# Reordering of the recurrent slots: early key/value turn, later output gate, and a separate stage for the full-width spread of the level-16 inverse

A Trainium2 kernel in raw Bass, reviewed for correctness before it was run.

## The reference

~~~python
import math
import jax, jax.numpy as jnp
from jax import lax
import numpy as np
D_MODEL = 1024
BATCH = 1
SEQ = 1024
DEPTH = 1
N_META = 16
D_MIX = D_MODEL
EPS = 1e-6
N_ATTN_HEADS = 8
ATTN_HEAD_DIM = 64
D_ATTN = N_ATTN_HEADS * ATTN_HEAD_DIM
Q_RANK = 256
KV_RANK = 128
N_IDX_HEADS = 4
IDX_DIM = 64
TOPK_MAX = 256
Q_BLOCK = 128
N_REL_BUCKETS = 32
REL_MAX_DIST = 128
N_GDN_HEADS = 4
GDN_HEAD_DIM = 128
D_GDN = N_GDN_HEADS * GDN_HEAD_DIM
CONV_WIDTH = 4
CHUNK = 64
IN_PROJ_SPLITS = (Q_RANK, KV_RANK, IDX_DIM, N_IDX_HEADS, D_ATTN, D_GDN, D_GDN, D_GDN, D_GDN, N_GDN_HEADS, N_GDN_HEADS)
D_IN_PROJ = Q_RANK + KV_RANK + IDX_DIM + N_IDX_HEADS + D_ATTN + 4 * D_GDN + 2 * N_GDN_HEADS
kernel_name = "hybrid_dsa_gdn_parallel_heads"
def _split_last(a, sizes):
    outs, start = [], 0
    for s in sizes:
        outs.append(a[..., start:start + s])
        start += s
    return outs
def _rms_norm(x, gain):
    xf = x.astype(jnp.float32)
    y = xf * lax.rsqrt(jnp.mean(xf * xf, axis=-1, keepdims=True) + EPS)
    return (y * gain.astype(jnp.float32)).astype(x.dtype)
def _l2_norm(x):
    return x * lax.rsqrt(jnp.sum(x * x, axis=-1, keepdims=True) + EPS)
def _pad_seq(a, before, after):
    widths = [(0, 0)] * a.ndim
    widths[1] = (before, after)
    return jnp.pad(a, widths)
def _t5_bucket(dist):
    n = jnp.maximum(dist, 0)
    max_exact = N_REL_BUCKETS // 2
    nf = jnp.maximum(n, 1).astype(jnp.float32)
    large = max_exact + (jnp.log(nf / max_exact) / math.log(REL_MAX_DIST / max_exact)
                         * (N_REL_BUCKETS - max_exact)).astype(jnp.int32)
    large = jnp.minimum(large, N_REL_BUCKETS - 1)
    return jnp.where(n < max_exact, n, large)
def _dsa_mixer(c_q, c_kv, k_idx, w_idx, g_cq, g_ckv, w_uq, w_ukv, w_q_idx, g_qn, g_kn, rel_table, topk):
    B, T, _ = c_q.shape
    cq = _rms_norm(c_q, g_cq)
    ckv = _rms_norm(c_kv, g_ckv)
    q = _rms_norm((cq @ w_uq).reshape(B, T, N_ATTN_HEADS, ATTN_HEAD_DIM), g_qn)
    k_lin, v = _split_last(ckv @ w_ukv, (D_ATTN, D_ATTN))
    k = _rms_norm(k_lin.reshape(B, T, N_ATTN_HEADS, ATTN_HEAD_DIM), g_kn)
    v = v.reshape(B, T, N_ATTN_HEADS, ATTN_HEAD_DIM)
    q_idx = (cq @ w_q_idx).reshape(B, T, N_IDX_HEADS, IDX_DIM)
    w_idx = w_idx * (N_IDX_HEADS ** -0.5)
    n_blk = -(-T // Q_BLOCK)
    Tp = n_blk * Q_BLOCK
    pad = Tp - T
    q_p, qi_p, wi_p = _pad_seq(q, 0, pad), _pad_seq(q_idx, 0, pad), _pad_seq(w_idx, 0, pad)
    k_p, v_p, ki_p = _pad_seq(k, 0, pad), _pad_seq(v, 0, pad), _pad_seq(k_idx, 0, pad)
    key_pos = jnp.arange(Tp, dtype=jnp.int32)
    scale = ATTN_HEAD_DIM ** -0.5
    def to_blocks(a):
        return jnp.moveaxis(a.reshape((B, n_blk, Q_BLOCK) + a.shape[2:]), 1, 0)
    def one_block(args):
        qb, qib, wb, t0 = args
        q_pos = t0 + jnp.arange(Q_BLOCK, dtype=jnp.int32)
        causal = key_pos[None, :] <= q_pos[:, None]
        idx_logits = jnp.einsum('bqhd,bsd->bqhs', qib, ki_p) * (IDX_DIM ** -0.5)
        idx_score = jnp.einsum('bqh,bqhs->bqs', wb, jax.nn.relu(idx_logits)).astype(jnp.float32)
        idx_score = jnp.where(causal[None], idx_score, -jnp.inf)
        _, sel = lax.top_k(idx_score, topk)
        valid = sel <= q_pos[None, :, None]
        kg = jax.vmap(lambda a, i: a[i])(k_p, sel)
        vg = jax.vmap(lambda a, i: a[i])(v_p, sel)
        bias = rel_table[_t5_bucket(q_pos[None, :, None] - sel)]
        logits = (jnp.einsum('bqhd,bqkhd->bqhk', qb, kg).astype(jnp.float32) * scale
                  + jnp.moveaxis(bias, -1, 2).astype(jnp.float32))
        logits = jnp.where(valid[:, :, None, :], logits, -jnp.inf)
        p = jax.nn.softmax(logits, axis=-1).astype(vg.dtype)
        return jnp.einsum('bqhk,bqkhd->bqhd', p, vg)
    t0s = jnp.arange(n_blk, dtype=jnp.int32) * Q_BLOCK
    out = lax.map(one_block, (to_blocks(q_p), to_blocks(qi_p), to_blocks(wi_p), t0s))
    return jnp.moveaxis(out, 0, 1).reshape(B, Tp, D_ATTN)[:, :T]
def _gdn_mixer(q, k, v, z, b, a, conv_w, a_log, dt_bias, g_out, n_front):
    B, T, _ = q.shape
    f32 = jnp.float32
    H, d = N_GDN_HEADS, GDN_HEAD_DIM
    qkv = jnp.concatenate([q, k, v], axis=-1).astype(f32)
    qkv = lax.conv_general_dilated(qkv, conv_w.astype(f32)[:, None, :], window_strides=(1,),
                                   padding=[(CONV_WIDTH - 1, 0)], dimension_numbers=('NWC', 'WIO', 'NWC'),
                                   feature_group_count=3 * D_GDN)
    qkv = jax.nn.silu(qkv)
    qc, kc, vc = _split_last(qkv, (D_GDN, D_GDN, D_GDN))
    qc = _l2_norm(qc.reshape(B, T, H, d)) * (d ** -0.5)
    kc = _l2_norm(kc.reshape(B, T, H, d))
    vc = vc.reshape(B, T, H, d)
    beta = jax.nn.sigmoid(b.astype(f32))
    g = -jnp.exp(a_log.astype(f32)) * jax.nn.softplus(a.astype(f32) + dt_bias.astype(f32))
    qc, kc, vc, beta, g = (_pad_seq(t, n_front, 0) for t in (qc, kc, vc, beta, g))
    Tc = T + n_front
    N = Tc // CHUNK
    def chunks4(t):
        return t.reshape(B, N, CHUNK, H, d).transpose(0, 3, 1, 2, 4)
    def chunks3(t):
        return t.reshape(B, N, CHUNK, H).transpose(0, 3, 1, 2)
    qc, kc, vc = chunks4(qc), chunks4(kc), chunks4(vc)
    beta, g = chunks3(beta), chunks3(g)
    decay = jnp.cumsum(g, axis=-1)
    tri = jnp.tril(jnp.ones((CHUNK, CHUNK), dtype=bool))
    strict = jnp.tril(jnp.ones((CHUNK, CHUNK), dtype=bool), -1)
    gamma = jnp.exp(jnp.where(tri, decay[..., :, None] - decay[..., None, :], -jnp.inf))
    kb = kc * beta[..., None]
    amat = jnp.eye(CHUNK, dtype=f32) + jnp.where(strict, jnp.einsum('bhncd,bhnsd->bhncs', kb, kc) * gamma, 0.0)
    u = lax.linalg.triangular_solve(amat, vc * beta[..., None], left_side=True, lower=True, unit_diagonal=True)
    w = lax.linalg.triangular_solve(amat, kb * jnp.exp(decay)[..., None], left_side=True, lower=True,
                                    unit_diagonal=True)
    aqk = jnp.where(tri, jnp.einsum('bhncd,bhnsd->bhncs', qc, kc) * gamma, 0.0)
    q_dec = qc * jnp.exp(decay)[..., None]
    k_dec = kc * jnp.exp(decay[..., -1:] - decay)[..., None]
    chunk_decay = jnp.exp(decay[..., -1])
    def step(S, xs):
        u_i, w_i, qd_i, kd_i, aqk_i, cd_i = xs
        v_new = u_i - jnp.einsum('bhcd,bhde->bhce', w_i, S)
        o = jnp.einsum('bhcd,bhde->bhce', qd_i, S) + jnp.einsum('bhcs,bhse->bhce', aqk_i, v_new)
        S = S * cd_i[..., None, None] + jnp.einsum('bhcd,bhce->bhde', kd_i, v_new)
        return S, o
    xs = tuple(jnp.moveaxis(t, 2, 0) for t in (u, w, q_dec, k_dec, aqk, chunk_decay))
    S0 = jnp.zeros((B, H, d, d), f32)
    _, o = lax.scan(step, S0, xs)
    o = o.transpose(1, 0, 3, 2, 4).reshape(B, Tc, H, d)[:, n_front:]
    o = _rms_norm(o, g_out) * jax.nn.silu(z.astype(f32).reshape(B, T, H, d))
    return o.reshape(B, T, D_GDN)
def _hybrid_layer(h, norm_gain, w_in, cq_norm_gain, ckv_norm_gain, w_uq, w_ukv, w_q_idx, q_norm_gain,
                  k_norm_gain, conv_w, a_log, dt_bias, gdn_norm_gain, w_out, rel_table, topk):
    hn = _rms_norm(h, norm_gain)
    proj = hn @ w_in
    (c_q, c_kv, k_idx, w_idx, z_attn, q_g, k_g, v_g, z_g, b_g, a_g) = _split_last(proj, IN_PROJ_SPLITS)
    o_attn = _dsa_mixer(c_q, c_kv, k_idx, w_idx, cq_norm_gain, ckv_norm_gain, w_uq, w_ukv, w_q_idx,
                        q_norm_gain, k_norm_gain, rel_table, topk) * jax.nn.silu(z_attn)
    o_gdn = _gdn_mixer(q_g, k_g, v_g, z_g, b_g, a_g, conv_w, a_log, dt_bias, gdn_norm_gain,
                       (-N_META) % CHUNK).astype(h.dtype)
    y = jnp.concatenate([o_attn.astype(h.dtype), o_gdn], axis=-1) @ w_out
    return h + y
def setup_inputs(seed: int = 0) -> dict:
    key = jax.random.key(seed)
    ks = jax.random.split(key, 20)
    nrm = jax.random.normal
    x = nrm(ks[0], (BATCH, SEQ, D_MODEL), jnp.float32)
    meta_tokens = nrm(ks[1], (N_META, D_MODEL), jnp.float32)
    rel_bias_table = 0.5 * nrm(ks[2], (N_REL_BUCKETS, N_ATTN_HEADS), jnp.float32)
    norm_gain = 1.0 + 0.02 * nrm(ks[3], (DEPTH, D_MODEL), jnp.float32)
    w_in = nrm(ks[4], (DEPTH, D_MODEL, D_IN_PROJ), jnp.float32) * D_MODEL ** -0.5
    cq_norm_gain = 1.0 + 0.02 * nrm(ks[5], (DEPTH, Q_RANK), jnp.float32)
    ckv_norm_gain = 1.0 + 0.02 * nrm(ks[6], (DEPTH, KV_RANK), jnp.float32)
    w_uq = nrm(ks[7], (DEPTH, Q_RANK, D_ATTN), jnp.float32) * Q_RANK ** -0.5
    w_ukv = nrm(ks[8], (DEPTH, KV_RANK, 2 * D_ATTN), jnp.float32) * KV_RANK ** -0.5
    w_q_idx = nrm(ks[9], (DEPTH, Q_RANK, N_IDX_HEADS * IDX_DIM), jnp.float32) * Q_RANK ** -0.5
    q_norm_gain = 1.0 + 0.02 * nrm(ks[10], (DEPTH, ATTN_HEAD_DIM), jnp.float32)
    k_norm_gain = 1.0 + 0.02 * nrm(ks[11], (DEPTH, ATTN_HEAD_DIM), jnp.float32)
    conv_w = nrm(ks[12], (DEPTH, CONV_WIDTH, 3 * D_GDN), jnp.float32) * CONV_WIDTH ** -0.5
    a_log = jnp.log(jax.random.uniform(ks[13], (DEPTH, N_GDN_HEADS), jnp.float32, minval=1.0, maxval=16.0))
    dt = jnp.exp(jax.random.uniform(ks[14], (DEPTH, N_GDN_HEADS), jnp.float32,
                                    minval=math.log(1e-3), maxval=math.log(1e-1)))
    dt_bias = dt + jnp.log(-jnp.expm1(-dt))
    gdn_norm_gain = 1.0 + 0.02 * nrm(ks[15], (DEPTH, GDN_HEAD_DIM), jnp.float32)
    w_out = nrm(ks[16], (DEPTH, D_MIX, D_MODEL), jnp.float32) * D_MIX ** -0.5
    return {"x": x, "meta_tokens": meta_tokens, "rel_bias_table": rel_bias_table, "norm_gain": norm_gain,
            "w_in": w_in, "cq_norm_gain": cq_norm_gain, "ckv_norm_gain": ckv_norm_gain, "w_uq": w_uq,
            "w_ukv": w_ukv, "w_q_idx": w_q_idx, "q_norm_gain": q_norm_gain, "k_norm_gain": k_norm_gain,
            "conv_w": conv_w, "a_log": a_log, "dt_bias": dt_bias, "gdn_norm_gain": gdn_norm_gain,
            "w_out": w_out}
def reference(x, meta_tokens, rel_bias_table, norm_gain, w_in, cq_norm_gain, ckv_norm_gain, w_uq, w_ukv,
              w_q_idx, q_norm_gain, k_norm_gain, conv_w, a_log, dt_bias, gdn_norm_gain, w_out):
    B, S, _ = x.shape
    topk = min(TOPK_MAX, S // 4)
    meta = jnp.broadcast_to(meta_tokens[None].astype(x.dtype), (B, N_META, D_MODEL))
    h = jnp.concatenate([meta, x], axis=1)
    for l in range(DEPTH):
        h = _hybrid_layer(h, norm_gain[l], w_in[l], cq_norm_gain[l], ckv_norm_gain[l], w_uq[l], w_ukv[l],
                          w_q_idx[l], q_norm_gain[l], k_norm_gain[l], conv_w[l], a_log[l], dt_bias[l],
                          gdn_norm_gain[l], w_out[l], rel_bias_table, topk)
    return h[:, N_META:]
_drawn_inputs = setup_inputs
def setup_inputs(seed=0):
    import zlib
    import numpy as np
    out = dict(_drawn_inputs(seed))
    spreads = {}
    factors = {'rel_bias_table': 3.254,
     'norm_gain': 4.288,
     'cq_norm_gain': 8.0,
     'ckv_norm_gain': 8.0,
     'q_norm_gain': 8.0,
     'k_norm_gain': 8.0,
     'gdn_norm_gain': 7.46}
    for name, (base, spread) in spreads.items():
        noise = np.random.default_rng([zlib.crc32(name.encode()), seed]).standard_normal(out[name].shape)
        drawn = base * np.exp(spread * noise) if base else spread * noise
        out[name] = __import__('jax').numpy.asarray(drawn.astype(out[name].dtype))
    for name, factor in factors.items():
        out[name] = (out[name] * factor).astype(out[name].dtype)
    return out
~~~

## The kernel before

This version passed the check below.

Parts that the change does not touch are left out, as marked.

~~~python
import math
from contextlib import ExitStack
import concourse.bass as bass
import numpy as np
from concourse import mybir
F32 = mybir.dt.float32
BF16 = mybir.dt.bfloat16
I32 = mybir.dt.int32
ALU = mybir.AluOpType
ACT = mybir.ActivationFunctionType
AX = mybir.AxisListType
D, SEQ, META, EPS = 1024, 1024, 16, 1e-6
T = META + SEQ
HA, DA = 8, 64
HG, DG = 4, 128
HI = 4
TOPK = 256
CONV = 4
NB = SEQ // 128
NT = NB + 1
ROWS = [META] + [128] * NB
OFF = [0] + [META + 128 * i for i in range(NB)]
KEYS = [META + 128 * (i + 1) for i in range(NB)]
SC0 = [sum(KEYS[:i]) for i in range(NB + 1)]
KD = D // 128
NA = 460
CHUNKS = [[(0, 272), (272, 656), (656, 1040)]] * 11 + [[(0, 448), (448, 848), (848, 1040)]]
FILL = -1.0e30
LOWEST = -3.0e38
MASKED = -1.5e38
TOPBITS = 32
N_REL = 32
N_R = 6
SKEW = 383
def rel_onehot():
    dist = np.arange(SKEW, dtype=np.int32)[::-1] - 127
    n = np.maximum(dist, 0)
    nf = np.maximum(n, 1).astype(np.float32)
    large = 16 + (np.log(nf / 16) / math.log(128 / 16) * 16).astype(np.int32)
    bucket = np.where(n < 16, n, np.minimum(large, 31))
    out = np.zeros((N_REL, SKEW), np.float32)
    out[bucket, np.arange(SKEW)] += 1.0
    out[N_REL - 1, :] -= 1.0
    return out
LEVELS = [2, 4, 8, 16, 32, 64]
PACE = 8
def levels(t):
    return LEVELS[:3] if t == 0 else LEVELS
def pre_list(t):
    return ["nat", "kk", "cc"] + [f"{c}{l}" for l in levels(t) for c in "xy"]
JOIN = 12
FIRST = [0, 2] + [JOIN + PACE * k for k in range(NT - 2)]
RECUR = [JOIN + 3, JOIN + 6] + [FIRST[t] + len(pre_list(t)) for t in range(2, NT)]
REC_0 = [(["v"], []), (["os"], []), (["ks"], [])]
REC_AT = [(["v"], []), ([], ["os"]), (["p0"], []), (["g", "p1"], []), (["p2"], ["yt", "ks"]), (["c", "p3"], []),
          (["p4", "p5", "f0"], []), (["p6", "p7", "f1"], [])]
LAST_TILE, BEFORE = NT - 1, NT - 2
RUN_DOWN = [[(LAST_TILE, "x64"), (BEFORE, "p4")], [(LAST_TILE, "y64"), (BEFORE, "p5"), (BEFORE, "f0")],
            [(LAST_TILE, "v"), (BEFORE, "p6")], [(LAST_TILE, "os"), (BEFORE, "p7"), (BEFORE, "f1")],
            [(LAST_TILE, "g"), (LAST_TILE, "p0")], [(LAST_TILE, "yt"), (LAST_TILE, "p1"), (LAST_TILE, "c")]] + [
            [(LAST_TILE, stage)] for stage in ("p2", "p3", "p4", "p5", "f0", "p6", "p7", "f1")]
def stage_at(t, slot):
    k = slot - FIRST[t]
    if t == 0 and k >= 2:
        k = k - 2 if k >= 4 else -1
    stages = pre_list(t)
    return stages[k] if 0 <= k < len(stages) else None
def slot_list():
    slots = []
    for slot in range(FIRST[LAST_TILE] + pre_list(LAST_TILE).index("x64")):
        order = []
        def pre(t):
            stage = stage_at(t, slot)
            if stage:
                order.extend((t, name) for name in (["rb"] if stage == "nat" and t in (0, 2) else []) + [stage])
        def rec(part):
            for t in range(NT):
                k, plan = slot - RECUR[t], REC_AT if t else REC_0
                if 0 <= k < len(plan):
                    for stage in plan[k][part]:
                        if stage == "ks":
                            order.extend([(t + 1, stage)] if t + 1 < NT else [])
                        else:
                            order.append((t, stage))
        older = [t for t in range(NT) if t < 2 or slot - FIRST[t] >= PACE]
        for t in older:
            pre(t)
        rec(0)
        for t in range(NT):
            if t not in older:
                pre(t)
        rec(1)
        order.extend((t, "rb") for t in [1, *range(3, NT)] if FIRST[t] == slot + 1)
        slots.append(order)
    return slots + RUN_DOWN
def pe_steps(t, stage):
    return {"nat": ["kn", "vn"], "os": ["o"] * (t > 0) + ["s"] * (t < NT - 1), "p5": ["out0"], "p7": ["out"],
            "f0": [], "f1": [], "c": [], "g": [], "rb": []}.get(stage, [] if stage[0] == "p" else [stage])
def dve_steps(t, stage):
    if stage[0] == "y" and stage != "yt":
        l = int(stage[1:])
        if l <= 16:
            return [f"tc{l}", f"ttc{l}", f"ttf{l}"] + ["tf16"] * (l == 16)
        return ["tfa", "tfb", "ttfa", "ttf32"] if l == 32 else ["ttf64"]
    return {"nat": ["kdec", "bv"], "rb": ["ga", "gq"], "ks": ["u0", "u1", "u2", "u"],
            "kk": ["at", "aq"], "cc": ["t1", "tc1", "ttc1", "ttf1"], "v": ["vnew"],
            "os": (["s0", "s1", "s2", "s"] if t else ["s"]) if t < NT - 1 else [], "g": ["y0", "y1", "y2", "y"],
            "f0": ["out0"], "f1": ["out"]}.get(stage, [])
def act_steps(t, stage):
    if stage[0] == "x":
        return [stage]
    return {"rb": [f"{g}{h}" for g in ("ga", "gq") for h in range(4)] + (["eq"] if t else []), "c": ["yt"],
            "os": ["so0", "so1", "so2", "so3", "ln", "ro"] if t else []}.get(stage, [])
def pool_steps(t, stage):
    ls = levels(t)
    if stage == "kk":
        return [f"m{l}" for l in ls[:2]]
    if stage[0] == "x":
        k = ls.index(int(stage[1:])) + 2
        return [f"m{ls[k]}"] if k < len(ls) else []
    return {"rb": ["qd"], "v": ["zg"]}.get(stage, []) if t else []
class Steps:
    def __init__(self, order, steps):
        self.value = {}
        for t, stage in order:
            for name in steps(t, stage):
                assert (t, name) not in self.value
                self.value[t, name] = len(self.value) + 1
    def __call__(self, t, name):
        return self.value[t, name]
def hybrid(nc, x, meta, rel, norm_gain, w_in, g_cq, g_ckv, w_uq, w_ukv, w_qi, g_qn, g_kn, conv_w, a_log,
           dt_bias, g_gdn, w_out, onehot, out):
    ctx = ExitStack()
    with ctx:
        def sb(name, shape, dt=F32):
            return ctx.enter_context(nc.sbuf_tensor(name, shape, dt))
        def sem(name):
            return ctx.enter_context(nc.semaphore(name))
        areaH = sb("areaH", [128, KD * T])
        areaW = sb("areaW", [128, 2 * KD * 512])
        areaC = sb("areaC", [128, 12 * (CONV - 1 + T)])
        areaQ = sb("areaQ", [128, 4 * SEQ + 4 * T + NT * 512])
        scores = sb("scores", [128, SC0[NB]])
        tmp = sb("tmp", [128, 2 * T])
        staging = sb("staging", [128, T])
        zst = staging[:, 0:1024].rearrange("p (s n) -> p s n", s=2)
        junk = sb("junk", [128, T], BF16)
        class Area:
            def __init__(self, ap):
                self.ap, self.at = ap, 0
            def take(self, *shape):
                n = int(np.prod(shape))
                v = self.ap[:, self.at:self.at + n]
                self.at += n
                assert self.at <= self.ap.shape[1], (self.at, self.ap.shape)
                if len(shape) == 2:
                    v = v.rearrange("p (a b) -> p a b", a=shape[0])
                if len(shape) == 3:
                    v = v.rearrange("p (a b c) -> p a b c", a=shape[0], b=shape[1])
                return v
        hT = areaH[:, :].rearrange("p (k t) -> p k t", k=KD)
        wslot = areaW[:, :].rearrange("p (s k n) -> p s k n", s=2, k=KD)
        c = Area(areaC)
        xin = c.take(2, D)
        cn = c.take(2, 512)
        qkn = c.take(2, 1024)
        cT = c.take(3, T)
        kiT = c.take(T)
        wuq = c.take(2, 512)
        wukv = c.take(1024)
        wqi = c.take(2, 256)
        qiT = c.ap[:, 0:2 * SEQ].rearrange("p (m t) -> p m t", m=2)
        sq2 = c.ap[:, 0:1024]
        PADT = CONV - 1 + T
# ... lines 175 to 178 left out
        R = areaQ[:, 0:N_R * T].rearrange("p (r t) -> p r t", r=N_R)
        a = Area(areaH)
        L = a.take(6, T)
# ... lines 182 to 199 left out
        def blocks(free, n):
            return [free.pop(0).rearrange("p (h t) -> p h t", h=HG) for _ in range(n)]
        kdec, bv, TTf, aq = (blocks(early, 2) + blocks(middle, 1) + blocks(late, 1) for _ in range(4))
        qd = blocks(late, 1) + blocks(early, 1) + blocks(middle, 1) + blocks(late, 1)
        AT, ATm0, ATm1, Tf, Xf = (blocks(early, 2) for _ in range(5))
        rowb = areaH[:, 6 * T:6 * T + 2048].rearrange("p (s c h t) -> p s c h t", s=2, c=2, h=HG)
        ATm = [ATm0, ATm1]
        compact = [early.pop(0) for _ in range(2)]
        TTc, Tc, Xc = ([b[:, 128 * j:128 * j + 128].rearrange("p (h t) -> p h t", h=HG) for b in compact]
                       for j in range(3))
        vnew, S = blocks(middle, 2)
# ... lines 211 to 255 left out
        ps = ctx.enter_context(nc.psum_tensor("ps", [128, 8, 512], F32))
        pf = ps[:, :, :].rearrange("p b n -> p (b n)")
        row_d = nc.dram_tensor("bias_row_scratch", [HA, SKEW], F32).ap()
        skew_d = nc.dram_tensor("skew_scratch", [HA, 128 * SKEW], F32).ap()
        za_d = nc.dram_tensor("gate_a_scratch", [NB, 128, 4, 128], F32).ap()
        zg_d = nc.dram_tensor("gate_g_scratch", [SEQ, 512], F32).ap()
        rv_d = nc.dram_tensor("row_factor_scratch", [2 * NT * 4, 128], F32).ap()
        oa_d = nc.dram_tensor("attn_scratch", [NB, 128, 512], F32).ap()
# ... lines 264 to 292 left out
        SLOTS = slot_list()
        REST = [entry for slot in SLOTS[JOIN + 3:] for entry in slot]
        ORDER = [entry for slot in SLOTS for entry in slot]
        PE, DV, AC, PO = (Steps(ORDER, f) for f in (pe_steps, dve_steps, act_steps, pool_steps))
        N_CONST, N_DCONST, N_PAR = 22, 3, 16 * 12
# ... lines 298 to 307 left out
        NP = HA * NB // 2
        HP = HA // 2
        LAG = 2
# ... lines 311 to 313 left out
        BLOCK = [4, 7, 6, 5, 3, 2, 1, 0]
        FULL = HP * BLOCK.index(NB - 1)
        GRP = [(p, tiles) for p in range(NP) for tiles in tiles_of(BLOCK[p // HP])]
        G0 = [sum(len(tiles_of(BLOCK[q // HP])) for q in range(p)) for p in range(NP + 1)]
        SQ_TILES = [(0, 4), (4, 7), (7, 9)]
        SQ = [(g, n) for g in range(2) for n in range(3)]
        SQP = 4
        EARLY = HP * (NB - 3)
# ... lines 322 to 348 left out
        RING = ring_steps()
        FLAT = [e for now in RING for e in now]
        AT_RING = {e[:2]: c for c, e in enumerate(FLAT)}
# ... lines 352 to 354 left out
        NARROW = sum(len(now) for now in RING[:EARLY + 3])
# ... lines 356 to 383 left out
        GROUPS = [None, zc, zc + 2048, zc + 512, zc + 1024, zc + 1536]
        WFREE = {2: (s_pA, NT), 3: (s_z, NB), 4: (s_z, 2 * NB), 5: (s_ch, 12)}
        CONV_POOL = 10
# ... lines 387 to 392 left out
        GATES = [(0,)] + [(2 * t - 1, 2 * t) for t in range(1, 7)] + [(13,), (14,), (15,)]
        QBANK = [1, 3, 5, 7]
        NQ = HI // 2 * (NB - 1)
        def index_at(p, par):
            return 2048 * (p % 2) + 1024 * par
        LAST = NB - 1
        TAIL, ROOM = KEYS[LAST] - 1024, KEYS[LAST - 1]
        assert NP + LAG + 1 - EARLY == JOIN + 3
        G_ABS, G_GG, G_DEC = 5, 8, 9
        G_CB, G_ALL = 14, 16
        ctx.enter_context(nc.allow_non_contiguous_dma(reason="gains and conv taps, a few KB, go one to a partition"))
        block = ctx.enter_context(nc.Block())
        @block.sync
        def _(sp):
# ... lines 407 to 463 left out
            def load_rows(t):
                if t >= 2:
                    sp.wait_ge(g_dve, DV(t - 2, "gq"))
                    if t > 2:
                        sp.wait_ge(g_act, AC(t - 2, "eq"))
# ... lines 469 to 526 left out
        def _(pool):
# ... lines 528 to 601 left out
            def recurrent(entries):
                for t, stage in entries:
                    if stage == "rb" and t:
                        pool.wait_ge(g_act, AC(t, "eq"))
                        q = qd[t % 4]
# ... lines 607 to 614 left out
                    if stage[0] == "x":
                        k = levels(t).index(int(stage[1:]))
                        if k + 2 < len(levels(t)):
                            pool.wait_ge(g_pe, PE(t, stage))
                            mask(t, k + 2)
                    if stage == "v" and t:
                        u = t - 1
                        pool.wait_ge(s_zg[u % 2], 16 * (u // 2 + 1))
                        z4 = zG[u % 2].rearrange("p (h d) -> p h d", h=HG)
                        nc.gpsimd.tensor_tensor(z4, z4, all_heads(ggd, 128), ALU.mult).then_inc(g_pool, 1)
            for p in range(NP):
# ... lines 626 to 642 left out
                if p > EARLY:
                    recurrent(SLOTS[p - EARLY - 1])
            for slot in SLOTS[NP - EARLY - 1:JOIN + 3]:
                recurrent(slot)
            recurrent(REST)
        @block.scalar
        def _(act):
            A = nc.scalar.activation
# ... lines 651 to 714 left out
            for n in range(HI * (NB - 1)):
# ... lines 716 to 721 left out
                if n == 7:
                    query(3)
                if n // HI == LAST - 2 and n % 2:
                    relu_rest(n % HI // 2)
            def norm_kq(t):
# ... lines 727 to 772 left out
            for m in range(11):
                for j in range(3):
                    conv_in(m, j)
                    if j == 1 and m:
                        conv_out(m - 1)
                if m == 0:
# ... lines 779 to 809 left out
            def recurrent(entries):
                for t, stage in entries:
                    n, s_, r_ = ROWS[t], t % 2, t % 4
                    b0, b1 = level_banks(t)
                    if stage == "rb":
                        for name, buf in (("ga", AT[s_]), ("gq", aq[r_])):
                            act.wait_ge(g_dve, DV(t, name))
                            for h in range(HG):
# ... lines 818 to 829 left out
                    if stage == "c":
                        act.wait_ge(g_pe, PE(t, "yt"))
                        nc.scalar.copy(yT, heads(5)).then_inc(g_act, 1)
                    if stage == "os" and t:
                        act.wait_ge(g_pe, PE(t, "o"))
                        if t > 1:
# ... lines 836 to 873 left out
        def _(dve):
            V = nc.vector
# ... lines 876 to 957 left out
            for n in range(HI * (NB - 1)):
# ... lines 959 to 970 left out
                if n == 5:
                    dve.wait_ge(s_gp, 1)
                    p1 = ps[:, 1, 0:8 * NT].rearrange("p (c t h) -> p c t h", c=2, h=4)
                    V.tensor_copy(dec, p1[:, 0])
                    glink(V.tensor_copy(tot, p1[:, 1]))
                    assert g[0] == G_DEC, g
            NI = NB - 1
# ... lines 978 to 1066 left out
            def read_ring(what, k):
# ... lines 1068 to 1070 left out
                if what == "turn":
                    dve.wait_ge(s_o, slot_free(k))
                    copy_group(V.tensor_copy, k).then_inc(s_rd, 1)
                elif what == "ssqT":
                    g, (lo, hi) = SQ[k][0], SQ_TILES[k % 3]
                    per_tile = bank.rearrange("p (t h r) -> p t h r", t=4, r=32)[:, :, :, 0]
# ... lines 1077 to 1079 left out
                    V.tensor_copy(ssq[:, full:hi, 4 * g:4 * g + 4], per_tile[:, full - lo:hi - lo]).then_inc(s_rd, 1)
                elif what == "rows":
                    V.tensor_copy(sums[0:2 * NT * 4, 0:128], bank[0:2 * NT * 4, 0:128]).then_inc(s_rd, 1)
                elif what == "meta":
                    V.tensor_copy(Lm.rearrange("p (g r) t -> p g r t", r=2)[:, :, k, :],
                                  bank[:, 0:HP * META].rearrange("p (g t) -> p g t", g=HP)).then_inc(s_rd, 1)
# ... lines 1086 to 1090 left out
                dve.wait_ge(s_rd, ring_read(AT_RING["scale", i])[1])
                if i:
                    dve.wait_ge(s_oo, 16 * i)
                else:
                    dve.wait_ge(s_cve, 12)
                V.tensor_tensor(oA, ps[:, 4, :], zA[:, i % 2, :], ALU.mult).then_inc(s_on, 1)
            def bank(b):
                return ps[:, b, :].rearrange("p (h t) -> p h t", h=HG)
            def flat(ap):
                return ap.rearrange("p h t -> p (h t)")
            bd32 = masks[:, 6, :].rearrange("p (b t) -> p b t", b=4).unsqueeze(1).broadcast_to([128, HG, 4, 32])
            def spread(dst, src):
                return V.tensor_tensor(dst.rearrange("p h (b t) -> p h b t", b=4),
                                       src.unsqueeze(2).broadcast_to([128, HG, 4, 32]), bd32, ALU.mult)
            def norm_keys(t):
                n, s_, r_ = ROWS[t], t % 2, t % 4
                dve.wait_ge(g_pe, PE(t, "kn"))
                V.tensor_tensor(kdec[r_][0:n], bank(place(t)[0])[0:n], per_head(skd[0:n, t], n), ALU.mult).then_inc(g_dve, 1)
                dve.wait_ge(g_pe, PE(t, "vn"))
                V.tensor_tensor(bv[r_][0:n], bank(place(t)[1])[0:n], per_head(beta[0:n, t], n), ALU.mult).then_inc(g_dve, 1)
            def exponents(t):
                n, s_, r_ = ROWS[t], t % 2, t % 4
                dve.wait_ge(s_rvl[s_], 32 * (t // 2 + 1))
                if t >= 2:
                    dve.wait_ge(g_pool, PO(t - 2, f"m{levels(t - 2)[-1]}"))
                if t >= 4:
                    dve.wait_ge(g_pe, PE(t - 4, "s"))
                V.tensor_tensor(AT[s_][0:n, :, 0:n], rowb[0:n, s_, 0, :, 0:n], all_heads(maskS[0:n, 0:n], n, n),
                                ALU.add).then_inc(g_dve, 1)
                V.tensor_tensor(aq[r_][0:n, :, 0:n], rowb[0:n, s_, 1, :, 0:n], all_heads(maskI[0:n, 0:n], n, n),
                                ALU.add).then_inc(g_dve, 1)
            def corrected(t):
                r_ = t % 4
                dve.wait_ge(g_pe, PE(t, "ks"))
                for h in range(HG):
                    V.scalar_tensor_tensor(bv[r_][:, h, :], bank(4)[:, h, :], skbe[:, t, h:h + 1], bv[r_][:, h, :],
                                           ALU.mult, ALU.add).then_inc(g_dve, 1)
            def products(t):
                n, s_, r_ = ROWS[t], t % 2, t % 4
                kk = pf[0:n, 512 * place(t)[0]:512 * place(t)[0] + 1024].rearrange("p (h g t) -> p h g t", h=HG, g=2)
                at, q = AT[s_], aq[r_]
                dve.wait_ge(g_pe, PE(t, "kk"))
                dve.wait_ge(g_act, AC(t, "gq3"))
                V.tensor_tensor(at[0:n, :, 0:n], kk[:, :, 1, 0:n], at[0:n, :, 0:n], ALU.mult).then_inc(g_dve, 1)
                V.tensor_tensor(q[0:n, :, 0:n], kk[:, :, 0, 0:n], q[0:n, :, 0:n], ALU.mult).then_inc(g_dve, 1)
            def base(t):
                s_, r_ = t % 2, t % 4
                b0, b1 = level_banks(t)
                blocks_ = ps[:, b0, 0:128].rearrange("p (h t) -> p h t", h=HG)
                dve.wait_ge(g_pe, PE(t, "cc"))
                V.tensor_tensor(blocks_, blocks_, all_heads(negc1, 128, 32), ALU.mult).then_inc(g_dve, 1)
                dve.wait_ge(g_dve, DV(t, "t1"))
                V.tensor_tensor(TTc[s_], blocks_, all_heads(ic, 128, 32), ALU.add).then_inc(g_dve, 1)
                dve.wait_ge(g_dve, DV(t, "tc1"))
                V.transpose(flat(Tc[s_]), flat(TTc[s_])).then_inc(g_dve, 1)
                spread(TTf[r_], TTc[s_]).then_inc(g_dve, 1)
            def merge(t, l):
                s_, r_ = t % 2, t % 4
                b0, b1 = level_banks(t)
                dve.wait_ge(g_pe, PE(t, f"y{l}"))
                if l <= 16:
                    V.tensor_tensor(Tc[s_], Tc[s_], ps[:, b1, 0:128].rearrange("p (h t) -> p h t", h=HG),
                                    ALU.subtract).then_inc(g_dve, 1)
                    dve.wait_ge(g_dve, DV(t, f"tc{l}"))
                    V.transpose(flat(TTc[s_]), flat(Tc[s_])).then_inc(g_dve, 1)
                    dve.wait_ge(g_dve, DV(t, f"ttc{l}"))
                    spread(TTf[r_], TTc[s_]).then_inc(g_dve, 1)
                    if l == 16:
                        spread(Tf[s_], Tc[s_]).then_inc(g_dve, 1)
                else:
                    if l == 32:
                        for q in (1, 3):
                            new, old = slice(32 * q, 32 * q + 32), slice(32 * q - 32, 32 * q)
                            V.tensor_tensor(Tf[s_][new, :, old], Tf[s_][new, :, old],
                                            ps[new, 2 * s_, 0:128].rearrange("p (h t) -> p h t", h=HG),
                                            ALU.subtract).then_inc(g_dve, 1)
                        for q in (1, 3):
                            new, old = slice(32 * q, 32 * q + 32), slice(32 * q - 32, 32 * q)
                            V.tensor_tensor(TTf[r_][old, :, new], TTf[r_][old, :, new],
                                            ps[old, 2 * s_ + 1, 0:128].rearrange("p (h t) -> p h t", h=HG),
                                            ALU.subtract).then_inc(g_dve, 1)
                    else:
                        V.tensor_tensor(TTf[r_][0:64, :, 64:128], TTf[r_][0:64, :, 64:128],
                                        ps[0:64, 2 * s_ + 1, 0:256].rearrange("p (h t) -> p h t", h=HG),
                                        ALU.subtract).then_inc(g_dve, 1)
            def state(t):
                dve.wait_ge(g_pe, PE(t, "s"))
                if t == 0:
                    V.tensor_copy(S, bank(4)).then_inc(g_dve, 1)
                    return
                for h in range(HG):
                    V.scalar_tensor_tensor(S[:, h, :], S[:, h, :], cd[:, t, h:h + 1], bank(4)[:, h, :], ALU.mult,
                                           ALU.add).then_inc(g_dve, 1)
            def gate_tile(t):
                u = t - 1
                dve.wait_ge(g_act, AC(t, "ro"))
                dve.wait_ge(g_pool, PO(t, "zg"))
                if u >= 2:
                    dve.wait_ge(g_pe, PE(t - 2, "yt"))
                for h in range(HG):
                    V.scalar_tensor_tensor(ygdn[u % 2][:, 128 * h:128 * h + 128], bank(5)[:, h, :],
                                           ro[:, h:h + 1], zG[u % 2][:, 128 * h:128 * h + 128], ALU.mult,
                                           ALU.mult).then_inc(g_dve, 1)
            def recurrent(entries):
                for t, stage in entries:
                    u = t - 1
                    if stage == "nat":
                        norm_keys(t)
                    elif stage == "rb":
                        exponents(t)
                    elif stage == "kk":
                        products(t)
                    elif stage == "cc":
                        base(t)
                    elif stage == "ks":
                        corrected(t)
                    elif stage == "v":
                        dve.wait_ge(g_pe, PE(t, "v"))
                        V.tensor_copy(vnew[0:ROWS[t]], bank(4)[0:ROWS[t]]).then_inc(g_dve, 1)
                    elif stage == "os" and t < NT - 1:
                        state(t)
                    elif stage == "g":
                        gate_tile(t)
                    elif stage[0] == "y" and stage != "yt":
                        merge(t, int(stage[1:]))
                    elif stage in ("f0", "f1"):
                        half_ = int(stage[1])
                        part = slice(512 * half_, 512 * half_ + 512)
                        dve.wait_ge(g_pe, PE(t, "out" if half_ else "out0"))
                        dve.wait_ge(s_xr[u % 2], 16 * (u // 2 + 1))
                        V.tensor_tensor(xres[u % 2][:, part], ps[:, 6 + half_, :], xres[u % 2][:, part],
                                        ALU.add).then_inc(g_dve, 1)
            for step in range(NP + LAG + 1):
                ops = logit_ops(step) if step < NP else []
                if ops:
                    dve.wait_ge(s_S, step + 1)
                    if step >= 3:
                        dve.wait_ge(s_ring, AT_RING["turn", G0[step - 2] - 1] + 1)
                if step == FULL:
                    read_ring("meta", 0)
                    read_ring("meta", 1)
                    dve.wait_ge(s_rd, ring_read(AT_RING["meta", 1])[1])
                if LAG <= step < NP and (step - LAG) % HP == HP - 1 or step == NP:
                    i = (step - LAG) // HP
                    dve.wait_ge(s_P, HA * (i + 1))
                    V.reciprocal(rinv[:, i % 2, :], rs[:, HA * i:HA * i + HA]).then_inc(s_ri, 1)
                for op in ops:
                    logits(*op)
                if step > LAG + 1 and (step - LAG - 1) % HP == HP - 1:
                    gate_block((step - LAG - 1) // HP)
                for what, k, who in RING[step]:
                    if who == "D" and what != "meta":
                        read_ring(what, k)
                if step == EARLY:
                    dve.wait_ge(s_o, G0[EARLY - HP])
                    glink(V.memset(AT[0], 0.0))
                    assert g[0] == G_ALL, g
                if step >= EARLY:
                    recurrent(SLOTS[step - EARLY])
                if step == SQP + len(SQ) + 2:
                    dve.wait_ge(s_ga, 4)
                    glink(V.scalar_tensor_tensor(rv1, ssq[:, :, 4:8], -0.5, dec, ALU.mult, ALU.add))
                    glink(V.tensor_tensor(rv1, rv1, lnb, ALU.add))
                    V.scalar_tensor_tensor(rv2, ssq[:, :, 0:4], -0.5, dec, ALU.mult, ALU.add)
                    glink(V.scalar_tensor_tensor(cb, ssq[:, :, 4:8], -0.5, dec, ALU.mult, ALU.subtract))
                    glink(V.tensor_scalar(rv2, rv2, -0.5 * math.log(DG), None, ALU.add))
                    glink(V.tensor_tensor(t2[:, :, 0:4], cb, tot, ALU.add))
                    assert g[0] == G_CB, g
                if step == SQP + len(SQ) + 4:
                    dve.wait_ge(s_ga, 8)
                    glink(V.tensor_scalar(skbe, skbe, -1.0, None, ALU.mult))
            recurrent(REST)
        @block.tensor
        def _(pe):
            mm, turn = nc.tensor.matmul, nc.tensor.transpose
            pe.wait_ge(s_const, 3)
            def turn_x(t):
                n = ROWS[t]
                pe.wait_ge(s_xn, t + 1)
                for b in range(2):
                    if t >= 2:
                        pe.wait_ge(s_hn, 2 * (t - 2) + b + 1)
# ... lines 1273 to 1453 left out
            def weigh(k):
                p, tiles = GRP[k]
                i, g = p // HP, p % HP
                if i and k == G0[HP * i]:
                    pe.wait_ge(s_on, i)
                pe.wait_ge(*ring_read(AT_RING["turn", k]))
# ... lines 1460 to 1496 left out
            def recurrent(entries):
                for t, stage in entries:
                    n, s_, r_, u = ROWS[t], t % 2, t % 4, t - 1
                    cols = slice(3 + OFF[t], 3 + OFF[t] + n)
                    b0, b1 = place(t) if stage in ("nat", "kk") else level_banks(t)
                    if stage == "nat":
                        if t == 1:
                            pe.wait_ge(g_dve, DV(0, "aq"))
                        if t == 2:
                            pe.wait_ge(s_red, 2 * NP)
                        if t >= 2:
                            pe.wait_ge(g_dve, DV(t - 2, f"ttf{levels(t - 2)[-1]}"))
                        for b, g in ((b0, 1), (b1, 2)):
                            for h in range(HG):
                                ins = turn(ps[0:n, b, 128 * h:128 * h + 128], conv4[:, g, h, cols], ident)
                            ins.then_inc(g_pe, 1)
                    elif stage == "kk":
                        pe.wait_ge(g_dve, DV(t, "bv"))
                        for h in range(HG):
                            o = pf[0:n, 512 * b0 + 256 * h:512 * b0 + 256 * h + 256]
                            ins = mm(o.rearrange("p (g t) -> p g t", g=2)[:, :, 0:n], conv4[:, 1, h, cols],
                                     conv4[:, 0:2, h, cols], start=True, stop=True)
                        ins.then_inc(g_pe, 1)
                    elif stage == "cc":
                        pe.wait_ge(g_dve, DV(t, "aq"))
                        for b in range(4):
# ... lines 1523 to 1525 left out
                        ins.then_inc(g_pe, 1)
                    elif stage[0] == "x":
                        l = int(stage[1:])
                        k = levels(t).index(l)
                        pe.wait_ge(g_pool, PO(t, f"m{l}"))
                        pe.wait_ge(g_dve, DV(t, {2: "ttc1", 64: "tfb"}.get(l, f"tc{l // 2}")))
                        for h in range(HG):
                            if l <= 32:
                                for b in range(4):
                                    rows = slice(32 * b, 32 * b + 32)
                                    ins = mm(ps[rows, b0, 32 * h:32 * h + 32], ATm[k % 2][s_][:, h, rows], Tc[s_][:, h, :],
                                             start=True, stop=True)
                            else:
                                ins = mm(ps[64:128, b0, 64 * h:64 * h + 64], ATm[k % 2][s_][:, h, 64:128], Tf[s_][:, h, 0:64],
                                         start=True, stop=True)
                        ins.then_inc(g_pe, 1)
                    elif stage[0] == "y" and stage != "yt":
                        l = int(stage[1:])
                        pe.wait_ge(g_act, AC(t, f"x{l}"))
                        pe.wait_ge(g_dve, DV(t, f"ttf{l // 2}"))
                        for h in range(HG):
                            if l <= 16:
# ... lines 1548 to 1562 left out
                        ins.then_inc(g_pe, 1)
                    elif stage == "ks":
                        pe.wait_ge(g_dve, DV(t - 1, "s"))
                        for h in range(HG):
                            ins = mm(col(4, h), conv4[:, 1, h, cols], S[:, h, :], start=True, stop=True)
                        ins.then_inc(g_pe, 1)
                    elif stage == "v":
                        pe.wait_ge(g_dve, DV(t, f"ttf{levels(t)[-1]}"))
                        pe.wait_ge(g_dve, DV(t, "u" if t else "bv"))
                        if t == 0:
                            pe.wait_ge(s_on, NB)
                        for h in range(HG):
                            ins = mm(ps[0:n, 4, 128 * h:128 * h + 128], TTf[r_][0:n, h, 0:n], bv[r_][0:n, h, :],
                                     start=True, stop=True)
                        ins.then_inc(g_pe, 1)
                    elif stage == "os":
                        pe.wait_ge(g_dve, DV(t, "vnew"))
                        if t:
                            pe.wait_ge(g_pool, PO(t, "qd"))
                            if t > 1:
                                pe.wait_ge(g_act, AC(t - 1, "yt"))
                            for h in range(HG):
                                mm(col(5, h), qd[r_][:, h, :], S[:, h, :], start=True, stop=False)
                                ins = mm(col(5, h), aq[r_][:, h, :], vnew[:, h, :], start=False, stop=True)
                            ins.then_inc(g_pe, 1)
                        for h in range(HG if t < NT - 1 else 0):
                            ins = mm(col(4, h), kdec[r_][0:n, h, :], vnew[0:n, h, :], start=True, stop=True)
                        if t < NT - 1:
                            ins.then_inc(g_pe, 1)
                    elif stage == "yt":
                        pe.wait_ge(g_dve, DV(t, "y"))
                        for j in range(4):
                            ins = turn(ps[:, 5, 128 * j:128 * j + 128], ygdn[u % 2][:, 128 * j:128 * j + 128], ident)
                        ins.then_inc(g_pe, 1)
                    elif stage[0] == "p":
                        if stage == "p0":
                            if t == 1:
                                pe.wait_ge(s_w[0], 16 * (2 + 3))
                                pe.wait_ge(s_w[1], 16 * (3 + 3))
                            pe.wait_ge(s_yc[u % 2], 16 * (u // 2 + 1))
                            if t > 1:
                                pe.wait_ge(g_dve, DV(t - 1, "out0"))
                        if stage == "p2" and t > 1:
                            pe.wait_ge(g_dve, DV(t - 1, "out"))
                        if stage == "p4":
                            pe.wait_ge(g_act, AC(t, "yt"))
                        q = int(stage[1])
                        part, half_ = q // 4, q // 2 % 2
# ... lines 1611 to 1615 left out
            for step in range(NP + LAG + 1):
# ... lines 1617 to 1624 left out
                for what, k, _ in RING[step]:
                    if what == "ssqT":
                        turn_sums(k)
                    elif what == "ssq":
                        sum_squares(k)
                    elif what == "rows":
                        turn_rows()
                    elif what == "turn":
                        turn_group(k)
                    elif what == "scale":
                        scale_rows(k)
                if step >= EARLY:
                    recurrent(SLOTS[step - EARLY])
            recurrent(REST)
_INS = ["x", "meta_tokens", "rel_bias_table", "norm_gain", "w_in", "cq_norm_gain", "ckv_norm_gain", "w_uq", "w_ukv",
        "w_q_idx", "q_norm_gain", "k_norm_gain", "conv_w", "a_log", "dt_bias", "gdn_norm_gain", "w_out", "onehot"]
def kernel(**inputs):
# ... lines 1642 to 1646 left out
    for name in _INS:
        arr = np.ascontiguousarray(inputs[name])
        arrays[f"in_{name}"] = arr
        args.append(nc.dram_tensor(f"in_{name}", arr.shape, mybir.dt.from_np(arr.dtype), kind="ExternalInput").ap())
    y = nc.dram_tensor("y", (1, SEQ, D), F32, kind="ExternalOutput").ap()
# ... lines 1652 to 1655 left out
~~~

## The change

The change retunes the order in which the engines walk the gated-delta-net slots. For tiles 3 and up, the `nat` stage moves to the front of its slot, so PE starts the key and value turns before the older tile's merge work. The gate `g` moves behind the newer tile's stage. The spread of the finished 32-wide inverse into `Tf` becomes its own stage `d` at the end of the `y16` slot, so that it no longer delays the newer tile's `cc` on the vector engine.

~~~diff
--- before.py
+++ after.py
@@ -51,9 +51,9 @@
 JOIN = 12
 FIRST = [0, 2] + [JOIN + PACE * k for k in range(NT - 2)]
 RECUR = [JOIN + 3, JOIN + 6] + [FIRST[t] + len(pre_list(t)) for t in range(2, NT)]
 REC_0 = [(["v"], []), (["os"], []), (["ks"], [])]
-REC_AT = [(["v"], []), ([], ["os"]), (["p0"], []), (["g", "p1"], []), (["p2"], ["yt", "ks"]), (["c", "p3"], []),
+REC_AT = [(["v"], []), ([], ["os"]), (["p0"], []), (["p1"], ["g"]), (["p2"], ["yt", "ks"]), (["c", "p3"], []),
           (["p4", "p5", "f0"], []), (["p6", "p7", "f1"], [])]
 LAST_TILE, BEFORE = NT - 1, NT - 2
 RUN_DOWN = [[(LAST_TILE, "x64"), (BEFORE, "p4")], [(LAST_TILE, "y64"), (BEFORE, "p5"), (BEFORE, "f0")],
             [(LAST_TILE, "v"), (BEFORE, "p6")], [(LAST_TILE, "os"), (BEFORE, "p7"), (BEFORE, "f1")],
@@ -82,28 +82,31 @@
                             order.extend([(t + 1, stage)] if t + 1 < NT else [])
                         else:
                             order.append((t, stage))
         older = [t for t in range(NT) if t < 2 or slot - FIRST[t] >= PACE]
-        for t in older:
+        newer = [t for t in range(NT) if t not in older]
+        turned = [t for t in newer if t > 2 and stage_at(t, slot) == "nat"]
+        for t in turned + older:
             pre(t)
         rec(0)
-        for t in range(NT):
-            if t not in older:
+        for t in newer:
+            if t not in turned:
                 pre(t)
         rec(1)
+        order.extend((t, "d") for t in older if stage_at(t, slot) == "y16")
         order.extend((t, "rb") for t in [1, *range(3, NT)] if FIRST[t] == slot + 1)
         slots.append(order)
     return slots + RUN_DOWN
 def pe_steps(t, stage):
     return {"nat": ["kn", "vn"], "os": ["o"] * (t > 0) + ["s"] * (t < NT - 1), "p5": ["out0"], "p7": ["out"],
-            "f0": [], "f1": [], "c": [], "g": [], "rb": []}.get(stage, [] if stage[0] == "p" else [stage])
+            "f0": [], "f1": [], "c": [], "d": [], "g": [], "rb": []}.get(stage, [] if stage[0] == "p" else [stage])
 def dve_steps(t, stage):
     if stage[0] == "y" and stage != "yt":
         l = int(stage[1:])
         if l <= 16:
-            return [f"tc{l}", f"ttc{l}", f"ttf{l}"] + ["tf16"] * (l == 16)
+            return [f"tc{l}", f"ttc{l}", f"ttf{l}"]
         return ["tfa", "tfb", "ttfa", "ttf32"] if l == 32 else ["ttf64"]
-    return {"nat": ["kdec", "bv"], "rb": ["ga", "gq"], "ks": ["u0", "u1", "u2", "u"],
+    return {"nat": ["kdec", "bv"], "d": ["tf16"], "rb": ["ga", "gq"], "ks": ["u0", "u1", "u2", "u"],
             "kk": ["at", "aq"], "cc": ["t1", "tc1", "ttc1", "ttf1"], "v": ["vnew"],
             "os": (["s0", "s1", "s2", "s"] if t else ["s"]) if t < NT - 1 else [], "g": ["y0", "y1", "y2", "y"],
             "f0": ["out0"], "f1": ["out"]}.get(stage, [])
 def act_steps(t, stage):
@@ -1154,10 +1157,8 @@
                     dve.wait_ge(g_dve, DV(t, f"tc{l}"))
                     V.transpose(flat(TTc[s_]), flat(Tc[s_])).then_inc(g_dve, 1)
                     dve.wait_ge(g_dve, DV(t, f"ttc{l}"))
                     spread(TTf[r_], TTc[s_]).then_inc(g_dve, 1)
-                    if l == 16:
-                        spread(Tf[s_], Tc[s_]).then_inc(g_dve, 1)
                 else:
                     if l == 32:
                         for q in (1, 3):
                             new, old = slice(32 * q, 32 * q + 32), slice(32 * q - 32, 32 * q)
@@ -1201,8 +1202,10 @@
                     elif stage == "kk":
                         products(t)
                     elif stage == "cc":
                         base(t)
+                    elif stage == "d":
+                        spread(Tf[t % 2], Tc[t % 2]).then_inc(g_dve, 1)
                     elif stage == "ks":
                         corrected(t)
                     elif stage == "v":
                         dve.wait_ge(g_pe, PE(t, "v"))
~~~

## The check

The check is the build for the chip, then a run in the instruction-level simulator with its race detector on. The run must end, and the outputs must be finite and agree with the reference within bounds. The ways it can end:

A. it passes
B. a data race: two accesses to the same memory (SBUF, PSUM or DRAM) that nothing orders, a PSUM bank conflict among them
C. a semaphore race: a wait that different increments can meet, or an increment or clear that is not ordered with a wait and can change what the wait sees
D. deadlock or hang: instructions wait on each other for ever, whether the build finds the cycle, the simulator stops, or the run times out
E. NaN or inf turns up in an output or on the way
F. wrong values: finite, but they differ from the reference by more than the check allows
G. a read of memory that was never written or still holds another tile's data, or an access out of bounds
H. the build refuses the kernel: no space, an operand or instruction that the hardware rules do not allow, or a check of the builder such as low-precision accumulation
I. the chip stops the program with an error

## The review, before the run

**Order and counts.** All engines walk one `ORDER`, and `Steps` numbers the increments from that same list. `d` yields `["tf16"]` for DVE and nothing for PE. The ACT and Pool step functions also fall through to an empty list. `y16` is at index 10 of `pre_list`, so `slot - FIRST[t] >= PACE` holds for t ≥ 2 and tile 1 is always older. Tile 0 has no level 16. Tiles 1 to 8 each get `d` exactly once, and `RUN_DOWN` starts only at `x64`. No count drifts.

**Early `nat`.** PE waits `ttf64` of t-2, which sits at FIRST[t-2]+14, at least two slots earlier. The banks of that parity are therefore free. `rb` of t still precedes `nat`, and its `PE(t - 4, "s")` wait frees `kdec` and `bv`. No wait points forward, so there is no deadlock.

**Late `g`.** `gate_tile` waits `ro`, `zg` and `yt` of t-2, all earlier entries. `yt` comes one slot later and waits `DV(t, "y")` before it overwrites bank 5. This is safe.

**`Tc` read by `d`.** DVE already waited `tc16` before its transpose, so the source is settled. The next writer of that `Tc` is `base(t + 2)`, behind `nat(t + 2)` and its `ttf64` wait. This is safe.

**`Tf`: `tf16` to `tfa`.** This is the doubtful place. `merge(t, 32)` reads and rewrites `Tf[s_][new, :, old]`, which `tf16` wrote. Its only wait is `dve.wait_ge(g_pe, PE(t, f"y{l}"))`. PE's `y32` waits `AC(t, "x32")` and `DV(t, "ttf16")`, and `x32` waits `tc16` and a Pool mask. None of these reaches `tf16`, and no visible wait names it.

The old order covered this indirectly:
- For most tiles, `cc(t+1)` followed `tf16` in the same slot. Its DVE self-waits on `t1` and `tc1` are higher counts, so they proved `tf16` complete.
- For tile 1, PE's `kk(2)` waited `bv(2)`, which came after `tf16`.
- For tile 8, `yt(7)` waited `y(7)`, which came after `tf16`.

The new order places `d` behind all of these. With tile 2 (FIRST 12):
- Slot 22, DVE: `tc16 ttc16 ttf16`, then `cc(3)`, then `u0..u` of `ks(2)`, then `tf16`.
- Slot 23 has no DVE step. PE runs `x32(2)`, `p3(1)` and `x2(3)`. `x2(3)` waits `ttc1(3)`, a lower count than `tf16`.
- Slot 24: DVE waits `y32(2)` and issues `tfa`, the very next DVE instruction after `tf16`.

For tiles 3 to 8, `g(t-1)` now precedes `d(t)`, so `yt(t-1)` waits exactly one count short of `tf16`. `corrected(t)` waits only `ks`, which depends on an older `s`.

Program order on DVE is therefore the only link. The Trainium skill's VectorE page says a same-engine read-after-write is not made safe by the drain and needs a semaphore. The code agrees everywhere else: `t1` to `tc1`, `tc` to `ttc`, and `glink` all wait on their own increments. A detector that demands those waits will see a write and a read-modify-write of `Tf` with nothing between them.

By simulated time the spread finishes well before `y32`, so the values would probably be right. The remaining doubt is whether the detector credits in-order issue, or whether a hidden line in the `x` or `y` stages of ACT or PE waits far enough.

**Numerics, shapes, initialisation.** The operands and arithmetic are unchanged. `Tf` is still fully written before use in program order.

**Least trusted:** `spread(Tf[t % 2], Tc[t % 2])` in stage `d`, against the level-32 subtract.

Chances: A 24, B 67, C 2, D 3, E 0.5, F 1.5, G 1, H 0.5, I 0.5.

Forecast: B

## The result

The version failed with a data race.

~~~text
RaceCondition: Single-core race (core 0)
READ(areaH) without proper synchronization with prior op WRITE(areaH) which is DVE instruction #912, but this READ is only synchronized with DVE instructions through #906.
Prior Instruction I-4123 : DVE TensorTensor out=[dt.float32@areaH_set+3648:[[8320, 128], [1, 512]]] in=[dt.float32@scores_set+1984:[[4736, 128], [32, 4], [0, 4], [1, 32]], dt.bfloat16@masks_set+768:[[896, 128], [0, 4], [1, 128]]] op=AluOpType.mult  update:S[gdn_dve]++1
Current Instruction I-4125 : DVE TensorTensor wait:S[gdn_pe]>=53 out=[dt.float32@areaH_set+269888:[[8320, 32], [128, 4], [1, 32]]] in=[dt.float32@areaH_set+269888:[[8320, 32], [128, 4], [1, 32]], dt.float32@ps_set+131072:[[4096, 32], [1, 128]]] op=AluOpType.subtract  update:S[gdn_dve]++1
~~~

## The repair

A later version passed the same check. Against the failing version:

~~~diff
--- before.py
+++ after.py
@@ -85,20 +85,20 @@
         older = [t for t in range(NT) if t < 2 or slot - FIRST[t] >= PACE]
         newer = [t for t in range(NT) if t not in older]
         turned = [t for t in newer if t > 2 and stage_at(t, slot) == "nat"]
         for t in turned + older:
             pre(t)
         rec(0)
         for t in newer:
             if t not in turned:
                 pre(t)
+        order.extend((t, "d") for t in older if stage_at(t, slot) == "y16")
         rec(1)
-        order.extend((t, "d") for t in older if stage_at(t, slot) == "y16")
         order.extend((t, "rb") for t in [1, *range(3, NT)] if FIRST[t] == slot + 1)
         slots.append(order)
     return slots + RUN_DOWN
 def pe_steps(t, stage):
     return {"nat": ["kn", "vn"], "os": ["o"] * (t > 0) + ["s"] * (t < NT - 1), "p5": ["out0"], "p7": ["out"],
             "f0": [], "f1": [], "c": [], "d": [], "g": [], "rb": []}.get(stage, [] if stage[0] == "p" else [stage])
 def dve_steps(t, stage):
     if stage[0] == "y" and stage != "yt":
         l = int(stage[1:])
@@ -1154,18 +1154,19 @@
                 if l <= 16:
                     V.tensor_tensor(Tc[s_], Tc[s_], ps[:, b1, 0:128].rearrange("p (h t) -> p h t", h=HG),
                                     ALU.subtract).then_inc(g_dve, 1)
                     dve.wait_ge(g_dve, DV(t, f"tc{l}"))
                     V.transpose(flat(TTc[s_]), flat(Tc[s_])).then_inc(g_dve, 1)
                     dve.wait_ge(g_dve, DV(t, f"ttc{l}"))
                     spread(TTf[r_], TTc[s_]).then_inc(g_dve, 1)
                 else:
                     if l == 32:
+                        dve.wait_ge(g_dve, DV(t, "tf16"))
                         for q in (1, 3):
                             new, old = slice(32 * q, 32 * q + 32), slice(32 * q - 32, 32 * q)
                             V.tensor_tensor(Tf[s_][new, :, old], Tf[s_][new, :, old],
                                             ps[new, 2 * s_, 0:128].rearrange("p (h t) -> p h t", h=HG),
                                             ALU.subtract).then_inc(g_dve, 1)
                         for q in (1, 3):
                             new, old = slice(32 * q, 32 * q + 32), slice(32 * q - 32, 32 * q)
                             V.tensor_tensor(TTf[r_][old, :, new], TTf[r_][old, :, new],
                                             ps[old, 2 * s_ + 1, 0:128].rearrange("p (h t) -> p h t", h=HG),
~~~

## Which parts matter

Each of these was run through the same check:

- only the part of the repair at lines 94 to 95 (from `rec(1)`) of the failing version: failed with a data race, as before
- only the part of the repair at lines 1163 to 1163 (from `for q in (1, 3):`) of the failing version: passed the check

## Why

**The fault.** The change takes `spread(Tf[s_], Tc[s_])` out of `merge(t, 16)` and makes it stage `d`, queued by `order.extend((t, "d") for t in older if stage_at(t, slot) == "y16")` after `rec(1)`. The next user of that buffer is `merge(t, 32)`, which reads and rewrites `Tf[s_][new, :, old]`. Its only wait is `dve.wait_ge(g_pe, PE(t, f"y{l}"))`, and nothing on that path names `tf16`.

**Which trip the message shows.** The write covers 512 columns from 3648 of `areaH` on 128 partitions. The read starts at 269888 = 32 × 8320 + 3648, that is partition 32, same column. It subtracts bank 0 rows 32 to 63. That is `tfa`, `q` = 1, on an even tile.

The wait is `S[gdn_pe]>=53`. PE increments up to `y32(2)` in slot 24 are:
- tile 0: 12
- `ks(1)`: 1
- tile 1 through `yt`: 20
- `ks(2)`: 1
- tile 2 through `y32`: 14
- tile 3 through `x2`: 5

The sum is 53, so the tile is 2.

**Why 906.** In slot 22 the vector engine issues `tc16 ttc16 ttf16` of tile 2, then `t1 tc1 ttc1 ttf1` of tile 3, then `u0 u1 u2 u`, then `tf16`. If `tf16` is #912 and the numbers are consecutive, `ttc1(3)` is #906. PE's increment 52 is `x2(3)`, and `x2` waits `ttc1`. A wait for 53 therefore proves #906 and nothing later, exactly as reported.

**Before the change.** `tf16` stood before `t1(3)`. The self-waits of `base(3)` on `t1` and `tc1` covered it by their higher counts. The protection was a side effect of the order.

**The repair.** The line `dve.wait_ge(g_dve, DV(t, "tf16"))` before the level-32 subtracts removes the fault; that part alone passed. It is a real cure. The count is reached only when `tf16` has completed, and it holds for every tile wherever `d` stands ahead of `y32`. It cannot hang, since `d` precedes `y32` in DVE order.

Moving `d` before `rec(1)` alone failed with a race again. By the count, slot 22 then runs `ttf1`, `tf16`, `u0`…, so `tf16(2)` still lies behind `ttc1(3)`. For tiles 3 to 8 the move would put `tf16` before `y0…y` of `g(t-1)`, which `yt(t-1)` waits for. That would cover them, but it was not run separately. The move is not needed for the pass.

The early `nat` has no part in the reported pair. Neither has the later `g`: `g(1)` falls in slot 21.

**Not settled.** For tile 1 the visible lines also put `d` behind `bv(2)`, the last DVE count that PE proves before `y32(1)`. Yet the report names tile 2. The ring work of steps 33 and 34 runs in between and is partly left out, so it may order the tile-1 pair; nothing shows it. The message of the run with only the move is not printed, so that it again concerned tile 2 is inferred. Whether tiles 3 to 8 would be reported in the failing version was not run.

## On a chip

Harm is not shown, and one model speaks against it. The Trainium skill's VectorE page says the drain between two vector instructions does not make a same-engine read-after-write safe and reports stale reads, and by the slot order `tfa(2)` is the next DVE instruction after `tf16(2)`; a stale `Tf` would give silently wrong values. Its copy case, however, found only about the writer's last 32 bf16 columns stale, the subtracts reach no further than column 479 of 512, and the wait for `y32` adds a delay of unknown length. The same page's model of held instructions, which no vendor document describes, also speaks against harm: `tfa(2)` starts in quadrant 1 right after `tf16(2)` in quadrant 0, so by that model it starts only when every earlier vector instruction has finished.

## The review in hindsight

The forecast and the place were right. The deciding step was to stop asking whether DVE issues `tf16` before `tfa`, and ask which count the wait proves: "`x2(3)` waits `ttc1(3)`, a lower count than `tf16`". The tool's 906 against 912 is that same gap, and the tile worked out, tile 2, is the one reported.

The review also explained why the old order passed, by finding the later waits that had covered `tf16` by accident.

One statement is true of the order, though the result does not show a race for each tile it covers. "The new order places `d` behind all of these" includes tile 1, whose subtract comes earlier, yet the report names tile 2. The visible lines support the statement. What orders tile 1, if anything, may lie in ring lines that are left out.

## What to carry to other kernels

When an instruction is moved later in an engine's order, list each later reader and writer of its output and each later writer of its inputs, and find the wait whose count is at or above that instruction's new count. A wait on a neighbour may have covered the old place by accident. Program order on the vector engine does not count as that wait for this check, and by the VectorE page it does not in general make a read after a write safe. Let the reader wait on the writer's own increment: here that alone passed, while moving the writer again alone failed.
